# A change to a kernel

A Trainium2 kernel in Tile. Each change is traced through the code before it is run; then its result is given, and at the end why.

## The inputs

From the reference program:

~~~python
D_MODEL = 1024
BATCH = 1
SEQ = 1024
DEPTH = 2
GRID_W = 64
ROPE_THETA = 10000.0
Q_BLOCK = 128
EPS = 1e-6
GQA_HEADS = 8
GQA_KV_HEADS = 2
GQA_GROUP = GQA_HEADS // GQA_KV_HEADS
GQA_HEAD_DIM = D_MODEL // 16
GQA_Q_W = GQA_HEADS * GQA_HEAD_DIM
GQA_KV_W = GQA_KV_HEADS * GQA_HEAD_DIM
MLA_HEADS = 8
MLA_NOPE_DIM = D_MODEL // 16
MLA_ROPE_DIM = D_MODEL // 32
MLA_V_DIM = D_MODEL // 16
MLA_QK_DIM = MLA_NOPE_DIM + MLA_ROPE_DIM
MLA_Q_RANK = (3 * D_MODEL) // 8
MLA_KV_RANK = D_MODEL // 4
MLA_OUT_W = MLA_HEADS * MLA_V_DIM
D_FF = 4 * D_MODEL
SPLIT_SIZES = (GQA_Q_W, GQA_KV_W, GQA_KV_W, MLA_Q_RANK, MLA_KV_RANK, MLA_ROPE_DIM, 2 * D_MODEL)
IN_W = sum(SPLIT_SIZES)
SPLIT_POINTS = [int(v) for v in np.cumsum(SPLIT_SIZES)[:-1]]
kernel_name = "hybrid_gqa_mla_sandwich_encoder"
_drawn_inputs = setup_inputs
def setup_inputs(seed: int = 0) -> dict:
    key = jax.random.key(seed)
    ks = jax.random.split(key, 20)
    f32 = jnp.float32
    def w(k, fan_in, fan_out):
        return jax.random.normal(k, (DEPTH, fan_in, fan_out), f32) * fan_in ** -0.5
    def gain(k, n):
        return 1.0 + 0.05 * jax.random.normal(k, (DEPTH, n), f32)
    return {
        "x": jax.random.normal(ks[0], (BATCH, SEQ, D_MODEL), f32),
        "w_in": w(ks[1], D_MODEL, IN_W),
        "b_gate": 0.1 * jax.random.normal(ks[2], (DEPTH, 2 * D_MODEL), f32),
        "q_norm_g": gain(ks[3], GQA_HEAD_DIM),
        "k_norm_g": gain(ks[4], GQA_HEAD_DIM),
        "q_a_norm_g": gain(ks[5], MLA_Q_RANK),
        "kv_a_norm_g": gain(ks[6], MLA_KV_RANK),
        "w_q_up": w(ks[7], MLA_Q_RANK, MLA_HEADS * MLA_QK_DIM),
        "w_kv_up": w(ks[8], MLA_KV_RANK, MLA_HEADS * (MLA_NOPE_DIM + MLA_V_DIM)),
        "w_branch_a": w(ks[9], GQA_Q_W, D_MODEL),
        "w_branch_b": w(ks[10], MLA_OUT_W, D_MODEL),
        "w_o": w(ks[11], D_MODEL, D_MODEL),
        "w_ffn_up": w(ks[12], D_MODEL, D_FF),
        "w_ffn_down": w(ks[13], D_FF, D_MODEL),
        "pre_mix_g": gain(ks[14], D_MODEL),
        "post_mix_g": gain(ks[15], D_MODEL),
        "pre_ffn_g": gain(ks[16], D_MODEL),
        "post_ffn_g": gain(ks[17], D_MODEL),
    }
def setup_inputs(seed=0):
    import zlib
    import numpy as np
    out = dict(_drawn_inputs(seed))
    spreads = {}
    factors = {'k_norm_g': 2.802, 'q_a_norm_g': 4.168}
    for name, (base, spread) in spreads.items():
        noise = np.random.default_rng([zlib.crc32(name.encode()), seed]).standard_normal(out[name].shape)
        drawn = base * np.exp(spread * noise) if base else spread * noise
        out[name] = __import__('jax').numpy.asarray(drawn.astype(out[name].dtype))
    for name, factor in factors.items():
        out[name] = (out[name] * factor).astype(out[name].dtype)
    return out
~~~

## The kernel

This version passes the check below. Parts that the changes do not touch are left out, as marked.

~~~python
import math
from contextlib import ExitStack
import concourse.bass as bass
import concourse.tile as tile
from concourse import mybir
from concourse.masks import make_identity
from concourse._compat import with_exitstack
F16 = mybir.dt.float16
F32 = mybir.dt.float32
I32 = mybir.dt.int32
AF = mybir.ActivationFunctionType
ALU = mybir.AluOpType
AX = mybir.AxisListType
PSUM = bass.MemoryType.PSUM
DRAM = bass.MemoryType.DRAM
EPS = 1e-6
# ... lines 17 to 19 left out
NM = 30
NPT = 6
NP = 4
NST = 2
NW = 4
# ... lines 25 to 34 left out
):
    nc = tc.nc
    V, S, G, TE, SY = nc.vector, nc.scalar, nc.gpsimd, nc.tensor, nc.sync
    depth = w_in.shape[0]
    D = 1024
    sb = ctx.enter_context(tc.tile_pool(name="sb", bufs=1))
    ps = ctx.enter_context(tc.tile_pool(name="ps", bufs=1, space=PSUM))
    dr = ctx.enter_context(tc.tile_pool(name="dr", bufs=1, space=DRAM))
    cnt = [0]
    def nm(s):
        cnt[0] += 1
        return f"{s}_{cnt[0]}"
    def mt(shape, dt=F16):
        return sb.tile(shape, dt, tag="m", name=nm("m"), bufs=NM)
    def ptt(shape, dt=F16):
        return sb.tile(shape, dt, tag="pt", name=nm("pt"), bufs=NPT)
    def wt(shape, dt=F16):
        return sb.tile(shape, dt, tag="w", name=nm("w"), bufs=NW)
    def wk(shape=(128, 1024), dt=F32):
        return sb.tile(list(shape), dt, tag="p", name=nm("p"), bufs=NP)
    def gt(shape, dt=F32):
# ... lines 56 to 76 stand in the diff
    V.memset(ones, 1.0)
    cosb = sb.tile([128, 8, 32], F32, tag="cosb", name="cosb")
    sinb = sb.tile([128, 8, 32], F32, tag="sinb", name="sinb")
    SY.dma_start(out=cosb, in_=cos_b.rearrange("(b p) d -> p b d", p=128))
    SY.dma_start(out=sinb, in_=sin_b.rearrange("(b p) d -> p b d", p=128))
    def ts(o, i, s1, op0, s2=None, op1=None, e=V):
        if op1 is None:
            e.tensor_scalar(out=o, in0=i, scalar1=s1, scalar2=None, op0=op0)
        else:
            e.tensor_scalar(out=o, in0=i, scalar1=s1, scalar2=s2, op0=op0, op1=op1)
    def tt(o, a, b, op, e=V):
        e.tensor_tensor(out=o, in0=a, in1=b, op=op)
    def mul(o, a, b, e=V):
        tt(o, a, b, ALU.mult, e)
    def sub(o, a, b, e=V):
        tt(o, a, b, ALU.subtract, e)
    def add(o, a, b, e=V):
        tt(o, a, b, ALU.add, e)
    def stt(o, a, s, b, op0, op1):
        V.scalar_tensor_tensor(out=o, in0=a, scalar=s, in1=b, op0=op0, op1=op1)
    def act(o, i, f=AF.Copy, **k):
        S.activation(o, i, f, **k)
    def pow2(b2, n, s, inv):
        t = sm(n, I32)
        ts(t, b2.bitcast(I32), 24, ALU.logical_shift_right)
        if s is not None:
            ts(s.bitcast(I32), t, -8388608.0, ALU.mult, 204.0 * 8388608.0, ALU.add)
        if inv is not None:
            ts(inv.bitcast(I32), t, 8388608.0, ALU.mult, 50.0 * 8388608.0, ALU.add)
    def rsqrt(v, n, scale=None):
# ... lines 107 to 123 left out
        if n == 1:
            ts(p, p, h, ALU.mult, 1.875, ALU.add)
        else:
            mul(p, p, h)
            ts(p, p, 1.875, ALU.add)
        if scale is None:
            mul(y2, y1, p)
        else:
            stt(y2, p, scale, y1, ALU.mult, ALU.mult)
# ... lines 133 to 161 stand in the diff
        res = []
        for _ in wprep_steps(blocks, alloc, res):
            pass
        return res
    def load_gain(gd, n, alloc=mt):
        g = alloc([128, n], F32)
        SY.dma_start(out=g, in_=gd.unsqueeze(0).broadcast_to([128, n]))
        return g
    def gain_b2(g, n, k):
        m, b = sm(), lay(1)
        V.tensor_reduce(out=m, in_=g, axis=AX.X, op=ALU.max, apply_absolute_value=True)
        mul(b, m, m)
        ts(b, b, float(k), ALU.mult)
        return b
    def transposes(src, n, w=128):
        tp = psB()
        for i in range(n):
            TE.transpose(tp[:w, i, :], src[:, i * w : (i + 1) * w], ident)
        return tp
    def utiles():
        return {(kh, th, hl): mt([128, 4, 512]) for th in range(2) for kh in range(2) for hl in range(2)}
    def rstd(srcs, k):
        n = len(srcs)
        ss, v = sm(n), sm(n)
# ... lines 186 to 189 left out
    def prenorm(tb0, xts, uns, g, su, U):
# ... lines 191 to 193 left out
        for i in range(n):
# ... lines 195 to 198 left out
            for kh in range(2):
                tp = transposes(un[:, kh * 512 : (kh + 1) * 512], 4)
# ... lines 201 to 203 left out
    def postnorm(tb0, srcs, g, xsrc, xdst, e):
# ... lines 205 to 210 left out
        for i, t in enumerate(srcs):
            stt(t, t, r[:, i : i + 1], g, ALU.mult, ALU.mult)
            add(t, t, xts[i], e)
            SY.dma_start(out=xdst[(tb0 + i) * 128 : (tb0 + i + 1) * 128, :], in_=t)
        return xts
    def kview(w, k0, nk, c0, n):
        return w[k0 * 128 : (k0 + nk) * 128, c0 : c0 + n].rearrange("(k p) n -> p k n", p=128)
    def mm3(o, lh, ll, rh, rl, first, last):
        TE.matmul(o, lh, rh, start=first, stop=False)
        TE.matmul(o, lh, rl, start=False, stop=False)
        TE.matmul(o, ll, rh, start=False, stop=last)
    x1 = [dr.tile([1024, D], F32, tag=f"x1{i}", name=f"x1{i}") for i in range(depth)]
# ... lines 223 to 229 stand in the diff
        SY.dma_start(out=g2[:, 0, :], in_=q_norm_g[l].unsqueeze(0).broadcast_to([128, 64]))
        SY.dma_start(out=g2[:, 1, :], in_=k_norm_g[l].unsqueeze(0).broadcast_to([128, 64]))
        cs = mt([128, 2, 8, 64], F32)
# ... lines 233 to 243 stand in the diff
            s_ = cs[:, 1].rearrange("p b (a h d) -> p b a h d", a=2, h=2)
            gg = g2[:, i, :].rearrange("p (a h d) -> p a h d", a=2, h=2)
# ... lines 246 to 382 stand in the diff
        TE.transpose(pd[:, :16], bg, ident[:16, :16])
        nbg = sb.tile([128, 16], F32, tag="nbg", name=nm("nbg"), bufs=1)
        V.tensor_copy(out=nbg, in_=pd[:, :16])
        gate_pos = [0]
        gate_live = {}
        NGM = 32 * 24
        def gate_matmuls(n):
            for _ in range(n):
                g, i = divmod(gate_pos[0], 24)
                nb, n2, th = g // 4, g // 2 % 2, g % 2
                wh, wl = wg[nb][0][0], wg[nb][1][0]
# ... lines 394 to 398 left out
                gate_pos[0] += 1
        gate_scale = {}
        def gate_out(g):
            nb, n, th = g // 4, g // 2, g % 2
            if nb not in gate_scale:
                gate_scale[nb] = lay(1)
                mul(gate_scale[nb], wg[nb][2], su_inv)
            e = gt([128, 512])
            act(e, gate_live.pop(g), AF.Identity, scale=gate_scale[nb], bias=nbg[:, n : n + 1])
# ... lines 408 to 414 stand in the diff
                for n in range(2):
                    oo = o[:, n * 512 : (n + 1) * 512]
# ... lines 417 to 422 stand in the diff
                q0 = (qb % 4) * 128
                qh_, ql_ = (QK[qb // 4, hl][:, i, q0 : q0 + 128] for hl in range(2))
                for n in range(2):
                    mm3(o[:, n * 512 : (n + 1) * 512], qh_, ql_, QK[n, 0][:, 2 + i, :], QK[n, 1][:, 2 + i, :], True, True)
            return f
        mla, wcache, prep = {}, {}, {}
        def mla_weights():
            w = []
            yield from wprep_steps([kview(w_kv_up[l], 0, 2, 0, 1024)], wt, w)
            (kvh,), (kvl,), kvinv, f2kv = w
            b2, b3 = sm(), sm()
            mul(b2, f2kv, b2ck)
            tt(b3, b2, b2kr, ALU.max)
# ... lines 436 to 446 stand in the diff
            (h,), (lo,), inv, f2 = w
            b2, s, iq, cq = sm(), lay(1), lay(1), lay(1)
# ... lines 449 to 463 stand in the diff
            qc, th, c0 = (pr % 2) * 192, tb // 4, (tb % 4) * 128
            pd = psD()
            for k in range(3):
                mm3(pd[:, :192], CQ[th, 0][:, k, c0 : c0 + 128], CQ[th, 1][:, k, c0 : c0 + 128],
                    wqh[:, k, qc : qc + 192], wql[:, k, qc : qc + 192], k == 0, k == 2)
            for k in range(2):
                mm3(pd[:, 192:448], CK[0][:, k, tb * 128 : (tb + 1) * 128], CK[1][:, k, tb * 128 : (tb + 1) * 128],
# ... lines 471 to 478 stand in the diff
            qk = w2[:, :384].rearrange("p (i d) -> p i d", d=96)
            act(qk[:, 0:2, :], pd[:, :192].rearrange("p (i d) -> p i d", d=96), AF.Copy, scale=cq)
            kv = pd[:, 192:448].rearrange("p (i d) -> p i d", d=128)
            act(qk[:, 2:4, 0:64], kv[:, :, 0:64], AF.Copy, scale=csk)
            vh = VB[:, 0, tb, :].rearrange("p (i d) -> p i d", d=64)
            act(vh, kv[:, :, 64:128], AF.Copy, scale=csv)
            stt(VB[:, 1, tb, :].rearrange("p (i d) -> p i d", d=64), kv[:, :, 64:128], csv, vh,
                ALU.mult, ALU.subtract)
            for i in range(2):
                ts(qk[:, 2 + i, 64:96], kro[:, tb, :], sk, ALU.mult, 1.0, ALU.mult, G)
            tmp = w2[:, 384:448].rearrange("p (i d) -> p i d", d=32)
            rope_b(qk[:, 0:2, 64:96], qk[:, 0:2, 64:96], tmp, tb, 2, G)
            prep[pr, tb] = qk
        def prep_trans(pr, tb):
            qk = prep.pop((pr, tb))
            QK = mla[pr][0]
            th, c0 = tb // 4, (tb % 4) * 128
            tp = psB()
            for i in range(4):
                TE.transpose(tp[:96, i, :], qk[:, i, :], ident)
            o = QK[th, 0][:, :, c0 : c0 + 128]
            act(o, tp[:96])
            sub(QK[th, 1][:, :, c0 : c0 + 128], tp[:96], o)
        YA = [[mt([128, 2, 1024]) for hl in range(2)] for i in range(2)]
        YB = []
        NU = 128
# ... lines 505 to 511 stand in the diff
            units.append(unit(u))
            pa = psA()
            units[u][0](pa)
            live[u] = pa
        def bias(u):
            nb = sm()
            V.tensor_scalar(out=gt([128, 1024], F16), in0=live[u], scalar1=units[u][1][:, 1:2], scalar2=None,
                            op0=ALU.mult, op1=ALU.min, accum_out=nb)
            live[u] = (live[u], nb)
        def expo(u):
            pa, nb = live[u]
# ... lines 523 to 531 left out
        def trans(u):
            P = live.pop(u)
            g, i, j = u // 4, units[u][7], units[u][8]
            if j == 0:
                PTs[g, i] = [ptt([128, 8, 256]) for hl in range(2)]
            ph, pl = PTs[g, i]
            tps = [transposes(P[:, hf * 512 : (hf + 1) * 512], 4) for hf in range(2)]
            for hf in range(2):
                act(ph[:, hf * 4 : hf * 4 + 4, j * 128 : (j + 1) * 128], tps[hf], AF.Copy, scale=PSC)
            def low():
                for hf in range(2):
                    stt(pl[:, hf * 4 : hf * 4 + 4, j * 128 : (j + 1) * 128], tps[hf], PSC,
                        ph[:, hf * 4 : hf * 4 + 4, j * 128 : (j + 1) * 128], ALU.mult, ALU.subtract)
            return low
        def av_part(g, part, pc):
            for c in range(part * 4, part * 4 + 4):
                for v, p in ((0, 0), (0, 1), (1, 0)):
                    for i in range(2):
                        VT, vc = units[g * 4 + 2 * i][2:4]
                        TE.matmul(pc[64 * i : 64 * i + 64, :256], VT[:, v, c, vc : vc + 64], PTs[g, i][p][:, c, :],
                                  start=(c == 0 and v == 0 and p == 0), stop=(c == 7 and v == 1))
            if part == 1:
                pend.append((g, pc))
        def av_out(g, pc):
            Y, pr, q2 = units[g * 4][4:7]
            o = Y[pr // 2][0][:, pr % 2, q2 * 256 : (q2 + 1) * 256]
# ... lines 558 to 601 stand in the diff
                    av_part(*av.pop(0))
# ... lines 603 to 621 stand in the diff
        sn = sinb[:, tb, :].rearrange("p (a e d) -> p a e d", a=2, e=2)
        for a in range(2):
            for e in range(2):
                mul(tr[:, :, a, e, :], rr[:, :, a, 1 - e, :],
                    sn[:, a, e, :].unsqueeze(1).to_broadcast([128, nh, 8]), e_)
        mul(o, r, cosb[:, tb, :].unsqueeze(1).to_broadcast([128, nh, 32]), e_)
        add(o, o, tmp, e_)
# ... lines 629 to 639 stand in the diff
        for _ in wo_weights(l, 1, wo[1]):
            pass
        ws = []
        for (h, lo, inv, _), iv in zip(mw[0], (ivA, ivB)):
            c = lay(1)
            mul(c, inv, iv)
            ws.append((h, lo, c))
        res = []
        for th in range(2):
            mf = [mt([128, 2, 512], F32) for _ in range(4)]
            ms = sm(8)
            for n in range(8):
# ... lines 652 to 655 left out
                pa = psA()
                for i, Y in ((0, YA), (1, YB)):
                    wh, wl, c = ws[i]
# ... lines 659 to 684 left out
        for tb in range(8):
# ... lines 686 to 705 left out
    def ffn(l, U, su_inv, wup0, wnext, tail):
        NCH = 8
        acc = [None] * 8
        st = {}
        wup, wdn = {0: wup0, 1: [up_weights(l, 1, b, wt) for b in range(2)]}, {}
        wdn[0] = down_weights(l, 0)
        def up(ch):
# ... lines 713 to 741 left out
            HT = [[mt([128, 2, 1024]) for hl in range(2)] for i in range(2)]
# ... lines 743 to 747 left out
        def down(ch):
# ... lines 749 to 754 left out
            for tb in range(8):
                pa = psA()
                for k in range(4):
                    hh, hl = (HT[k // 2][e][:, k % 2, tb * 128 : (tb + 1) * 128] for e in range(2))
# ... lines 759 to 772 left out
        for ch in range(1, NCH):
            up(ch)
            down(ch - 1)
        down(NCH - 1)
    def gain_scale(gd):
        g = load_gain(gd, D)
        b2 = gain_b2(g, D, D)
        s, inv = lay(1), lay(1)
        pow2(b2, 1, s, inv)
# ... lines 782 to 803 stand in the diff
        Uf = utiles()
        wup0 = [up_weights(l, 0, b, mt) for b in range(2)]
        out_proj(l, res, wo, gm, xcur, gp, sf, Uf)
        last = l == depth - 1
        nxt = {}
# ... lines 809 to 815 stand in the diff
            uns = postnorm(tb, a, hold["gpost"], x1[l], x2[l], G if tb < 6 else V)
            if not last:
                prenorm(tb, a, uns, hold["gain"][0], hold["gain"][2], nxt)
        ffn(l, Uf, sf_inv, wup0, ffn_next, tail)
        if not last:
            U, w1 = nxt, hold["w1"]
            _, b2u, su, su_inv = hold["gain"]
        xcur = x2[l]
_INS = ['x', 'w_in', 'b_gate', 'q_norm_g', 'k_norm_g', 'q_a_norm_g', 'kv_a_norm_g',
        'w_q_up', 'w_kv_up', 'w_branch_a', 'w_branch_b', 'w_o', 'w_ffn_up', 'w_ffn_down',
        'pre_mix_g', 'post_mix_g', 'pre_ffn_g', 'post_ffn_g']
def _rope_tables(seq, rot, grid_w=64, theta=10000.0):
# ... lines 828 to 832 left out
    inv = np.float32(theta) ** (-np.arange(0, half, 2, dtype=np.float32) / np.float32(half))
# ... lines 834 to 838 left out
def kernel(**inputs):
# ... lines 840 to 846 left out
    def put(name, a):
        arrays[f"in_{name}_dram"] = a
        args.append(nc.dram_tensor(f"in_{name}_dram", a.shape, _mybir.dt.from_np(a.dtype), kind="ExternalInput").ap())
# ... lines 850 to 852 left out
    cb, sb_ = _rope_tables(1024, 32)
# ... lines 854 to 860 left out
~~~

## The check

Each version is built for the chip and then run in the instruction-level simulator with its race detector on. The run must end, and the outputs must be finite and agree with the reference within bounds. A version can fail by a data race, a semaphore race, a deadlock, NaN or inf, wrong values, a read of memory that it has not written, or a refusal by the build. The simulator fills memory that was never written with NaN and refuses most reads of bytes that still belong to an earlier tile. Tile gives a tile its slot at its first write; tiles of one tag take their slots in the order in which the code first writes them, while other ready work may be reordered; a deadlock over slots is found when the kernel is built.

## Change 1, to the kernel above

~~~diff
--- before.py
+++ after.py
@@ -56,21 +56,20 @@
         return sb.tile(shape, dt, tag="g", name=nm("g"), bufs=NG)
     def sm(n=1, dt=F32):
         if n <= 4:
-            return sb.tile([128, 4], dt, tag="sm", name=nm("sm"), bufs=40)[:, :n]
-        return sb.tile([128, 16], dt, tag="sm16", name=nm("sm16"), bufs=8)[:, :n]
+            return sb.tile([128, 4], dt, tag="sm", name=nm("sm"), bufs=28)[:, :n]
+        return sb.tile([128, 16], dt, tag="sm16", name=nm("sm16"), bufs=7)[:, :n]
     def sc(n=1):
         assert n <= 4
-        return sb.tile([128, 4], F32, tag="sc", name=nm("sc"), bufs=16)[:, :n]
+        return sb.tile([128, 4], F32, tag="sc", name=nm("sc"), bufs=8)[:, :n]
     def lay(n):
-        return sb.tile([128, 4], F32, tag="lay", name=nm("lay"), bufs=48)[:, :n]
+        return sb.tile([128, 4], F32, tag="lay", name=nm("lay"), bufs=32)[:, :n]
     def psA(cols=1024):
         return ps.tile([128, 1024], F32, tag="A", name=nm("A"), bufs=2)[:, :cols]
     def psB():
-        return ps.tile([128, 4, 128], F32, tag="B", name=nm("B"), bufs=2)
+        return ps.tile([128, 4, 128], F32, tag="B", name=nm("B"), bufs=4)
     def psC():
-        return ps.tile([128, 512], F32, tag="C", name=nm("C"), bufs=1)
-    def psD():
-        return ps.tile([128, 512], F32, tag="D", name=nm("D"), bufs=1)
+        return psB().rearrange("p a b -> p (a b)")
+    psD = psC
     ident = sb.tile([128, 128], F32, tag="ident", name="ident")
     make_identity(nc, ident)
     ones = sb.tile([128, 128], F32, tag="ones", name="ones")
@@ -133,29 +132,45 @@
         return y2
     def bcast(ap, n):
         return ap.to_broadcast([128, n])
-    def wprep_steps(blocks, alloc, res):
+    def wprep_steps(blocks, alloc, res, cut=1):
         nb = len(blocks)
-        fs = lay(nb)
-        sts, hs, ls = [], [], []
-        for i, b in enumerate(blocks):
+        hs, ls, parts = [], [], []
+        def flat(t):
+            return t.rearrange("p k n -> p (k n)")
+        fs = sm(nb * cut)
+        sts = []
+        for b in blocks:
             _, nk, n = b.shape
-            st = sb.tile([128, 2048], F32, tag="st", name=nm("st"), bufs=NST)
-            st = st[:, : nk * n].rearrange("p (k n) -> p k n", n=n)
-            SY.dma_start(out=st, in_=b)
+            sts.append(sb.tile([128, 2048], F32, tag="st", name=nm("st"), bufs=NST)[:, : nk * n])
+            SY.dma_start(out=sts[-1].rearrange("p (k n) -> p k n", n=n), in_=b)
+        yield 1
+        for b, st in zip(blocks, sts):
+            _, nk, n = b.shape
             h, lo = alloc([128, nk, n]), alloc([128, nk, n])
-            act(h, st, AF.Square, accum_out=fs[:, i : i + 1])
-            sts.append(st), hs.append(h), ls.append(lo)
-            yield 1
+            hs.append(h), ls.append(lo)
+            m = nk * n // cut
+            for j in range(cut):
+                p = slice(j * m, j * m + m)
+                i = len(parts)
+                parts.append((st[:, p], flat(h)[:, p], flat(lo)[:, p]))
+                act(parts[i][1], parts[i][0], AF.Square, accum_out=fs[:, i : i + 1])
+                yield 1
+        f1 = fs
+        if nb * cut > 1:
+            f1 = sm()
+            V.tensor_reduce(out=f1, in_=fs, axis=AX.X, op=ALU.add)
         pd = psB()[:, 0, :]
-        for i in range(nb):
-            TE.matmul(pd[:, 0:1], ones, fs[:, i : i + 1], start=(i == 0), stop=(i == nb - 1))
+        TE.matmul(pd[:, 0:1], ones, f1, start=True, stop=True)
         f2, s, inv = lay(1), lay(1), lay(1)
         V.tensor_copy(out=f2, in_=pd[:, 0:1])
         pow2(f2, 1, s, inv)
         res += [hs, ls, inv, f2]
         yield 1
-        for st, h, lo in zip(sts, hs, ls):
-            act(h, st, AF.Copy, scale=s)
+        for st, h, lo in parts:
+            if cut > 1:
+                ts(h, st, s, ALU.mult, 1.0, ALU.mult, G)
+            else:
+                act(h, st, AF.Copy, scale=s)
             stt(lo, st, s, h, ALU.mult, ALU.subtract)
             yield 1
     def wprep(blocks, alloc):
@@ -223,7 +238,8 @@
     x2 = [dr.tile([1024, D], F32, tag=f"x2{i}", name=f"x2{i}") for i in range(depth - 1)] + [out]
     gates_d = [dr.tile([16, 128, 1024], F32, tag=f"gd{i}", name=f"gd{i}") for i in range(depth)]
     def mix_weights(l):
-        return [wprep([kview(w_in[l], 0, 8, cb * 256, 256)], wt) for cb in range(2)]
+        w = [[], []]
+        return w, [wprep_steps([kview(w_in[l], 0, 8, c, 256)], wt, r) for c, r in zip((512, 0), w)]
     def mixer(l, U, su_inv, b2u, w1, wnext):
         wi = w_in[l]
         g2 = mt([128, 2, 64], F32)
@@ -233,11 +249,11 @@
         SY.dma_start(out=cs[:, 0], in_=cos_a.rearrange("(b p) d -> p b d", p=128))
         SY.dma_start(out=cs[:, 1], in_=sin_a.rearrange("(b p) d -> p b d", p=128))
         tabs = []
-        sqk, iqk = lay(2), lay(2)
+        sk, iqk = lay(1), lay(1)
+        b2gq, b2gk = (gain_b2(g2[:, i, :], 64, k) for i, k in enumerate((1, 64)))
+        pow2(b2gk, 1, sk, iqk)
+        ts(g2[:, 1, :], g2[:, 1, :], sk, ALU.mult)
         for i in range(2):
-            b2 = gain_b2(g2[:, i, :], 64, 64)
-            pow2(b2, 1, sqk[:, i : i + 1], iqk[:, i : i + 1])
-            ts(g2[:, i, :], g2[:, i, :], sqk[:, i : i + 1], ALU.mult)
             tb_ = mt([128, 2, 8, 64], F32)
             mul(tb_[:, 0], cs[:, 0], g2[:, i, :].unsqueeze(1).to_broadcast([128, 8, 64]))
             o = tb_[:, 1].rearrange("p b (a h d) -> p b a h d", a=2, h=2)
@@ -246,137 +262,169 @@
             for h in range(2):
                 mul(o[:, :, :, h, :], s_[:, :, :, h, :], gg[:, :, 1 - h, :].unsqueeze(1).to_broadcast([128, 8, 2, 16]))
             tabs.append(tb_)
-        kapA = lay(2)
-        mul(kapA[:, 0:1], iqk[:, 0:1], iqk[:, 1:2])
-        ts(kapA[:, 1:2], kapA[:, 0:1], -0.125, ALU.mult)
-        ts(kapA[:, 0:1], kapA[:, 0:1], 0.125, ALU.mult)
-        Q = {}
-        KHH = KLL = VA = None
+        U0 = [[U[k // 4, th, 0] for k in range(8)] for th in range(2)]
+        U1 = [[U[k // 4, th, 1] for k in range(8)] for th in range(2)]
+        def proj(pa, tb, wh, wl):
+            th, c0 = tb // 4, (tb % 4) * 128
+            for k in range(8):
+                mm3(pa, U0[th][k][:, k % 4, c0 : c0 + 128], U1[th][k][:, k % 4, c0 : c0 + 128],
+                    wh(k), wl(k), k == 0, k == 7)
+        def rope_a(z, b_, tab, tbs, nh):
+            q6 = z.rearrange("p t (h a e d) -> p t h a e d", h=nh, a=2, e=2)
+            b6 = b_.rearrange("p t (h a e d) -> p t h a e d", h=nh, a=2, e=2)
+            n = tbs.stop - tbs.start
+            sn = tab[:, 1, tbs, :].rearrange("p t (a e d) -> p t a e d", a=2, e=2)
+            for a in range(2):
+                for e in range(2):
+                    mul(b6[:, :, :, a, e, :], q6[:, :, :, a, 1 - e, :],
+                        sn[:, :, a, e, :].unsqueeze(2).to_broadcast([128, n, nh, 16]), G)
+            q4 = z.rearrange("p t (h d) -> p t h d", d=64)
+            mul(q4, q4, tab[:, 0, tbs, :].unsqueeze(2).to_broadcast([128, n, nh, 64]))
+        def twice(z, b_, nh):
+            qd = gt([128, nh, 2, 64])
+            z, b_ = (t.rearrange("p (h d) -> p h d", d=64) for t in (z, b_))
+            add(qd[:, :, 0, :], z, b_)
+            add(qd[:, :, 1, :], z, b_, G)
+            return qd.rearrange("p h e d -> p (h e d)")
+        (wkvh,), (wkvl,), winv, f2 = w1[0]
+        wq, wkv = [], []
+        steps_q = wprep_steps([kview(wi, 4 * i, 4, 768, 384) for i in range(2)], ptt, wq)
+        steps_kv = wprep_steps([kview(wi, 4 * i, 4, 1152, 288) for i in range(2)], mt, wkv)
+        KHH, KLL = mt([128, 2, 1024]), mt([128, 2, 1024])
+        VA = mt([128, 2, 8, 128])
         ivA = lay(1)
-        wg = []
-        for cb in range(3):
-            (wh,), (wl,), winv, f2 = w1[cb]
-            if cb == 1:
-                wq = wprep([kview(wi, 4 * i, 4, 768, 384) for i in range(2)], ptt)
-            elif cb == 2:
-                wkv = wprep([kview(wi, 4 * i, 4, 1152, 288) for i in range(2)], mt)
-            c = sc()
-            mul(c, winv, su_inv)
-            nh = 4 if cb < 2 else 2
-            n = nh * 64
-            tab = tabs[0] if cb < 2 else tabs[1]
-            if cb < 2:
-                for th in range(2):
-                    Q[cb, th] = mt([128, 4, 512])
-            else:
-                KHH, KLL = mt([128, 2, 1024]), mt([128, 2, 1024])
-                VA = mt([128, 2, 8, 128])
-                b2, sv, cv = sm(), sc(), sc()
-                mul(b2, f2, b2u)
-                pow2(b2, 1, sv, ivA)
-                mul(cv, c, sv)
-            for th in range(2):
-                z, b_ = wk([128, 4, n]), wk([128, 4, n])
-                for t in range(4):
-                    tb, c0 = th * 4 + t, t * 128
-                    pa = psA(256)
-                    for k in range(8):
-                        mm3(pa, U[k // 4, th, 0][:, k % 4, c0 : c0 + 128], U[k // 4, th, 1][:, k % 4, c0 : c0 + 128],
-                            wh[:, k, :], wl[:, k, :], k == 0, k == 7)
-                    act(z[:, t, :], pa[:, :n], AF.Copy, scale=c)
-                    if cb == 2:
-                        act(VA[:, 0, tb, :], pa[:, 128:256], AF.Copy, scale=cv)
-                        stt(VA[:, 1, tb, :], pa[:, 128:256], cv, VA[:, 0, tb, :], ALU.mult, ALU.subtract)
-                hh = 4 * nh
-                act(b_, z, AF.Square)
-                ss, v = sm(hh), sm(hh)
-                V.tensor_reduce(out=ss, in_=b_.rearrange("p t (h d) -> p (t h) d", d=64), axis=AX.X, op=ALU.add)
-                ts(v, ss, 1.0 / 64, ALU.mult, EPS, ALU.add)
-                r = rsqrt(v, hh)
-                q3 = z.rearrange("p t (h d) -> p (t h) d", d=64)
-                mul(q3, q3, r.unsqueeze(2).to_broadcast([128, hh, 64]))
-                q6 = z.rearrange("p t (h a e d) -> p t h a e d", h=nh, a=2, e=2)
-                b6 = b_.rearrange("p t (h a e d) -> p t h a e d", h=nh, a=2, e=2)
-                sn = tab[:, 1, th * 4 : th * 4 + 4, :].rearrange("p t (a e d) -> p t a e d", a=2, e=2)
-                for a in range(2):
-                    for e in range(2):
-                        mul(b6[:, :, :, a, e, :], q6[:, :, :, a, 1 - e, :],
-                            sn[:, :, a, e, :].unsqueeze(2).to_broadcast([128, 4, nh, 16]))
-                q4 = z.rearrange("p t (h d) -> p t h d", d=64)
-                b4 = b_.rearrange("p t (h d) -> p t h d", d=64)
-                mul(q4, q4, tab[:, 0, th * 4 : th * 4 + 4, :].unsqueeze(2).to_broadcast([128, 4, nh, 64]))
-                for t in range(4):
-                    tb, c0 = th * 4 + t, t * 128
-                    qd = gt([128, nh, 2, 64])
-                    add(qd[:, :, 0, :], q4[:, t], b4[:, t])
-                    add(qd[:, :, 1, :], q4[:, t], b4[:, t], G)
-                    tp = transposes(qd.rearrange("p h e d -> p (h e d)"), nh)
-                    if cb < 2:
-                        o = Q[cb, th][:, :, c0 : c0 + 128]
-                        act(o, tp)
-                        sub(o[64:128], tp[64:128], o[64:128])
-                    else:
-                        o = KHH[:, :, tb * 128 : (tb + 1) * 128]
-                        act(o, tp[:, :2, :])
-                        sub(KLL[:, :, tb * 128 : (tb + 1) * 128], tp[:, :2, :], o)
-            if cb == 0:
-                w1.append(wprep([kview(wi, 0, 8, 512, 256)], wt))
-            else:
-                wg.append(wprep([kview(wi, 0, 8, 1440 + (cb - 1) * 256, 256)], wt))
+        c, b2, sv, cv = sc(), sm(), sc(), sc()
+        mul(c, winv, su_inv)
+        mul(b2, f2, b2u)
+        pow2(b2, 1, sv, ivA)
+        mul(cv, c, sv)
+        for th in range(2):
+            z, b_ = wk([128, 4, 128]), wk([128, 4, 128])
+            for t in range(4):
+                tb = th * 4 + t
+                pa = psA(256)
+                proj(pa, tb, lambda k: wkvh[:, k, :], lambda k: wkvl[:, k, :])
+                act(z[:, t, :], pa[:, :128], AF.Copy, scale=c)
+                act(VA[:, 0, tb, :], pa[:, 128:256], AF.Copy, scale=cv)
+                stt(VA[:, 1, tb, :], pa[:, 128:256], cv, VA[:, 0, tb, :], ALU.mult, ALU.subtract)
+            for _ in (steps_q, steps_kv)[th]:
+                pass
+            act(b_, z, AF.Square)
+            ss, v = sm(8), sm(8)
+            V.tensor_reduce(out=ss, in_=b_.rearrange("p t (h d) -> p (t h) d", d=64), axis=AX.X, op=ALU.add)
+            ts(v, ss, 1.0 / 64, ALU.mult, EPS, ALU.add)
+            r = rsqrt(v, 8)
+            q3 = z.rearrange("p t (h d) -> p (t h) d", d=64)
+            mul(q3, q3, r.unsqueeze(2).to_broadcast([128, 8, 64]))
+            rope_a(z, b_, tabs[1], slice(th * 4, th * 4 + 4), 2)
+            for t in range(4):
+                tb = th * 4 + t
+                tp = transposes(twice(z[:, t], b_[:, t], 2), 2)
+                o = KHH[:, :, tb * 128 : (tb + 1) * 128]
+                act(o, tp[:, :2, :])
+                sub(KLL[:, :, tb * 128 : (tb + 1) * 128], tp[:, :2, :], o)
         gqk = mt([128, 640], F32)
         SY.dma_start(out=gqk[:, :384], in_=q_a_norm_g[l].unsqueeze(0).broadcast_to([128, 384]))
         SY.dma_start(out=gqk[:, 384:], in_=kv_a_norm_g[l].unsqueeze(0).broadcast_to([128, 256]))
         b2cq, b2ck = gain_b2(gqk[:, :384], 384, 384), gain_b2(gqk[:, 384:], 256, 256)
-        scq, icq, sck, ick = lay(1), lay(1), lay(1), lay(1)
-        pow2(b2cq, 1, scq, icq)
-        pow2(b2ck, 1, sck, ick)
-        qh, ql, qinv, _ = wq
+        qh, ql, qinv, f2q = wq
         kh_, kl_, kinv, f2kr = wkv
-        b2kr = lay(1)
+        b2kr, icq, ick = lay(1), lay(1), lay(1)
+        c2, cs2, b2, s = sc(2), sc(2), sm(2), sm(2)
         mul(b2kr, f2kr, b2u)
-        c2, cs2 = sc(2), sc(2)
-        mul(c2[:, 0:1], qinv, su_inv)
-        mul(c2[:, 1:2], kinv, su_inv)
-        mul(cs2[:, 0:1], c2[:, 0:1], scq)
-        mul(cs2[:, 1:2], c2[:, 1:2], sck)
+        for i, (g_, f2, inv, ic, k) in enumerate(((b2cq, f2q, qinv, icq, 384), (b2ck, f2kr, kinv, ick, 256))):
+            mul(b2[:, i : i + 1], f2, b2u)
+            mul(b2[:, i : i + 1], b2[:, i : i + 1], g_)
+            ts(b2[:, i : i + 1], b2[:, i : i + 1], 1.0 / k, ALU.mult)
+            pow2(b2[:, i : i + 1], 1, s[:, i : i + 1], ic)
+            mul(c2[:, i : i + 1], inv, su_inv)
+        mul(cs2, c2, s)
         CQ = {(th, hl): mt([128, 3, 512]) for th in range(2) for hl in range(2)}
         CK = [mt([128, 2, 1024]) for hl in range(2)]
         kro = sb.tile([128, 8, 32], F32, tag="kro", name=nm("kro"))
-        for th in range(2):
-            cns = []
-            ss, v = sm(8), sm(8)
-            for t in range(4):
-                tb, c0 = th * 4 + t, t * 128
-                pa = psA()
-                for k in range(8):
-                    uh = U[k // 4, th, 0][:, k % 4, c0 : c0 + 128]
-                    ul = U[k // 4, th, 1][:, k % 4, c0 : c0 + 128]
-                    mm3(pa[:, :384], uh, ul, qh[k // 4][:, k % 4, :], ql[k // 4][:, k % 4, :], k == 0, k == 7)
-                    mm3(pa[:, 512:800], uh, ul, kh_[k // 4][:, k % 4, :], kl_[k // 4][:, k % 4, :], k == 0, k == 7)
-                cn = wk()
-                cns.append(cn)
-                act(cn[:, 704:960], pa[:, 512:768], AF.Square, scale=c2[:, 1:2], accum_out=ss[:, 4 + t : 5 + t])
-                act(cn[:, :384], pa[:, :384], AF.Square, scale=c2[:, 0:1], accum_out=ss[:, t : t + 1])
-                ts(cn[:, :384], pa[:, :384], cs2[:, 0:1], ALU.mult)
-                act(cn[:, 384:640], pa[:, 512:768], AF.Copy, scale=cs2[:, 1:2])
-                act(cn[:, 640:672], pa[:, 768:800], AF.Copy, scale=c2[:, 1:2])
-                rope_b(kro[:, tb, :].unsqueeze(1), cn[:, 640:672].unsqueeze(1), cn[:, 672:704].unsqueeze(1), tb, 1, G)
-            ts(v[:, 0:4], ss[:, 0:4], 1.0 / 384, ALU.mult, EPS, ALU.add)
-            ts(v[:, 4:8], ss[:, 4:8], 1.0 / 256, ALU.mult, EPS, ALU.add)
-            r = rsqrt(v, 8)
-            for t in range(4):
-                tb, c0 = th * 4 + t, t * 128
-                cn = cns[t]
-                stt(cn[:, :384], cn[:, :384], r[:, t : t + 1], gqk[:, :384], ALU.mult, ALU.mult)
-                stt(cn[:, 384:640], cn[:, 384:640], r[:, 4 + t : 5 + t], gqk[:, 384:], ALU.mult, ALU.mult)
-                tp = transposes(cn[:, :384], 3)
-                o = CQ[th, 0][:, :, c0 : c0 + 128]
-                act(o, tp[:, :3, :])
-                sub(CQ[th, 1][:, :, c0 : c0 + 128], tp[:, :3, :], o)
-                tp = transposes(cn[:, 384:640], 2)
-                o = CK[0][:, :, tb * 128 : (tb + 1) * 128]
-                act(o, tp[:, :2, :])
-                sub(CK[1][:, :, tb * 128 : (tb + 1) * 128], tp[:, :2, :], o)
+        ssc = sm(16)
+        for tb in range(8):
+            th, c0 = tb // 4, (tb % 4) * 128
+            pa = psA()
+            proj(pa[:, :384], tb, lambda k: qh[k // 4][:, k % 4, :], lambda k: ql[k // 4][:, k % 4, :])
+            proj(pa[:, 512:800], tb, lambda k: kh_[k // 4][:, k % 4, :], lambda k: kl_[k // 4][:, k % 4, :])
+            cn = wk()
+            stt(cn[:, :384], pa[:, :384], cs2[:, 0:1], gqk[:, :384], ALU.mult, ALU.mult)
+            stt(cn[:, 384:640], pa[:, 512:768], cs2[:, 1:2], gqk[:, 384:], ALU.mult, ALU.mult)
+            act(cn[:, 640:672], pa[:, 768:800], AF.Copy, scale=c2[:, 1:2])
+            sq = gt([128, 1024], F16)
+            act(sq[:, :384], pa[:, :384], AF.Square, scale=c2[:, 0:1], accum_out=ssc[:, tb : tb + 1])
+            act(sq[:, 384:640], pa[:, 512:768], AF.Square, scale=c2[:, 1:2], accum_out=ssc[:, 8 + tb : 9 + tb])
+            rope_b(kro[:, tb, :].unsqueeze(1), cn[:, 640:672].unsqueeze(1), cn[:, 672:704].unsqueeze(1), tb, 1, G)
+            for o0, n, dst in ((0, 3, [CQ[th, hl][:, :, c0 : c0 + 128] for hl in range(2)]),
+                               (384, 2, [CK[hl][:, :, tb * 128 : (tb + 1) * 128] for hl in range(2)])):
+                tp = transposes(cn[:, o0 : o0 + n * 128], n)
+                act(dst[0], tp[:, :n, :])
+                sub(dst[1], tp[:, :n, :], dst[0])
+        vc = sm(16)
+        ts(vc[:, :8], ssc[:, :8], 1.0 / 384, ALU.mult, EPS, ALU.add)
+        ts(vc[:, 8:], ssc[:, 8:], 1.0 / 256, ALU.mult, EPS, ALU.add)
+        rc = sb.tile([128, 16], F32, tag="rc", name=nm("rc"))
+        rsc = sb.tile([128, 4, 8], F32, tag="rsc", name=nm("rsc"))
+        V.tensor_copy(out=rc, in_=rsqrt(vc, 16))
+        Q, wg, q_live, q_c, q_ss = {}, [], {}, {}, {}
+        kq = sb.tile([128, 2, 2, 16, 2], F32, tag="kq", name=nm("kq"))
+        def q_mm(cb, tb):
+            (wh,), (wl,), inv, f2 = w1[1 + cb]
+            if tb == 0:
+                Q[cb, 0], Q[cb, 1] = mt([128, 4, 512]), mt([128, 4, 512])
+                b2, s, iq = sm(), sm(), lay(1)
+                mul(b2, f2, b2u)
+                mul(b2, b2, b2gq)
+                pow2(b2, 1, s, iq)
+                c, cz, kp = lay(1), lay(1), lay(1)
+                mul(c, inv, su_inv)
+                mul(cz, c, s)
+                mul(kp, iq, iqk)
+                ts(kp, kp, 0.125, ALU.mult)
+                q_c[cb] = c, cz, kp
+            pa = psB().rearrange("p a b -> p (a b)")[:, :256]
+            proj(pa, tb, lambda k: wh[:, k, :], lambda k: wl[:, k, :])
+            q_live[cb, tb] = pa
+        def q_evac(cb, tb):
+            pa = q_live[cb, tb]
+            c, cz, _ = q_c[cb]
+            if tb % 4 == 0:
+                q_ss[cb, tb // 4] = sm(16)
+            zz = gt([128, 2, 1, 256])
+            z, b_ = zz[:, 0], zz[:, 1]
+            act(b_[:, 0, :], pa, AF.Square, scale=c)
+            act(z[:, 0, :], pa, AF.Copy, scale=cz)
+            V.tensor_reduce(out=q_ss[cb, tb // 4][:, (tb % 4) * 4 : (tb % 4) * 4 + 4],
+                            in_=b_[:, 0, :].rearrange("p (h d) -> p h d", d=64), axis=AX.X, op=ALU.add)
+            rope_a(z, b_, tabs[0], slice(tb, tb + 1), 4)
+            q_live[cb, tb] = twice(z[:, 0], b_[:, 0], 4)
+        def q_trans(cb, tb):
+            c0 = (tb % 4) * 128
+            tp = transposes(q_live.pop((cb, tb)), 4)
+            o = Q[cb, tb // 4][:, :, c0 : c0 + 128]
+            act(o, tp)
+            sub(o[64:128], tp[64:128], o[64:128])
+        def q_kappa(cb, th):
+            v = sm(16)
+            ts(v, q_ss.pop((cb, th)), 1.0 / 64, ALU.mult, EPS, ALU.add)
+            r = rsqrt(v, 16)
+            ts(kq[:, cb, th, :, 0], r, q_c[cb][2], ALU.mult)
+            ts(kq[:, cb, th, :, 1], kq[:, cb, th, :, 0], -1.0, ALU.mult)
+        def in_weights(c, res):
+            return wprep_steps([kview(wi, 0, 8, c, 256)], wt, res)
+        for tb in range(8):
+            q_mm(0, tb)
+            q_evac(0, tb)
+            q_trans(0, tb)
+            if tb % 4 == 3:
+                q_kappa(0, tb // 4)
+        w1.append([])
+        for _ in in_weights(256, w1[2]):
+            pass
+        wg.append([])
+        for _ in in_weights(1440, wg[0]):
+            pass
         bg = gt([16, 128])
         SY.dma_start(out=bg, in_=b_gate[l].rearrange("(n p) -> n p", p=128))
         pd = psD()
@@ -408,7 +456,7 @@
             SY.dma_start(out=gates_d[l][n, :, th * 512 : (th + 1) * 512], in_=e)
         def gate_weights(nb):
             wg.append([])
-            yield from wprep_steps([kview(wi, 0, 8, 1440 + nb * 256, 256)], wt, wg[nb])
+            yield from in_weights(1440 + nb * 256, wg[nb])
         def qkA(h, qb):
             def f(o):
                 st = Q[h // 4, qb // 4][:, h % 4, (qb % 4) * 128 : (qb % 4 + 1) * 128]
@@ -417,6 +465,8 @@
                     TE.matmul(oo, st, KHH[:, h // 4, n * 512 : (n + 1) * 512], start=True, stop=False)
                     TE.matmul(oo, st, KLL[:, h // 4, n * 512 : (n + 1) * 512], start=False, stop=True)
             return f
+        def kapA(h, qb):
+            return kq[:, h // 4, qb // 4, (qb % 4) * 4 + h % 4, :]
         def qkB(pr, i, qb):
             def f(o):
                 QK = mla[pr][0]
@@ -436,11 +486,11 @@
             sk, ik, sv, iv = lay(1), lay(1), lay(1), lay(1)
             pow2(b3, 1, sk, ik)
             pow2(b2, 1, sv, iv)
-            ckv, csk, csv = lay(1), lay(1), lay(1)
+            ckv = lay(1)
             mul(ckv, kvinv, ick)
-            mul(csk, ckv, sk)
-            mul(csv, ckv, sv)
-            wcache["kv"] = (kvh, kvl, sk, ik, csk, csv, iv)
+            for i, s in ((2, sk), (3, sv)):
+                ts(rsc[:, i, :], rc[:, 8:], ckv, ALU.mult, s, ALU.mult)
+            wcache["kv"] = (kvh, kvl, sk, ik, iv)
         def mla_qweights(i):
             w = []
             yield from wprep_steps([kview(w_q_up[l], 0, 3, i * 384, 384)], wt, w)
@@ -449,15 +499,15 @@
             mul(b2, f2, b2cq)
             pow2(b2, 1, s, iq)
             mul(cq, inv, icq)
-            mul(cq, cq, s)
+            ts(rsc[:, i, :], rc[:, :8], cq, ALU.mult, s, ALU.mult)
             kap = lay(2)
             mul(kap[:, 0:1], iq, wcache["kv"][3])
             ts(kap[:, 1:2], kap[:, 0:1], -1.0 / math.sqrt(96.0), ALU.mult)
             ts(kap[:, 0:1], kap[:, 0:1], 1.0 / math.sqrt(96.0), ALU.mult)
-            wcache["q", i] = (h, lo, cq, kap)
+            wcache["q", i] = (h, lo, kap)
         def prep_mm(pr, tb):
             kvh, kvl = wcache["kv"][:2]
-            wqh, wql, _, kap = wcache["q", pr // 2]
+            wqh, wql, kap = wcache["q", pr // 2]
             if tb == 0:
                 QK = {(th, hl): mt([96, 4, 512]) for th in range(2) for hl in range(2)}
                 mla[pr] = (QK, mt([128, 2, 8, 128]), kap)
@@ -471,8 +521,8 @@
                     kvh[:, k, pr * 256 : (pr + 1) * 256], kvl[:, k, pr * 256 : (pr + 1) * 256], k == 0, k == 1)
             prep[pr, tb] = pd
         def prep_evac(pr, tb):
-            _, _, sk, _, csk, csv, _ = wcache["kv"]
-            cq = wcache["q", pr // 2][2]
+            sk = wcache["kv"][2]
+            cq, csk, csv = (rsc[:, i, tb : tb + 1] for i in (pr // 2, 2, 3))
             VB = mla[pr][1]
             pd = prep[pr, tb]
             w2 = gt([128, 512])
@@ -505,7 +555,7 @@
         def unit(u):
             pr, q2, i, j = u // 16 % 4, u // 4 % 4, u // 2 % 2, u % 2
             if u < 64:
-                return qkA(2 * pr + i, 2 * q2 + j), kapA, VA, (pr // 2) * 64, YA, pr, q2, i, j
+                return qkA(2 * pr + i, 2 * q2 + j), kapA(2 * pr + i, 2 * q2 + j), VA, (pr // 2) * 64, YA, pr, q2, i, j
             return qkB(pr, i, 2 * q2 + j), mla[pr][2], mla[pr][1], i * 64, YB, pr, q2, i, j
         units, live, PTs, av, pend = [], {}, {}, [], []
         def scores(u):
@@ -558,44 +608,47 @@
             act(o, pc[:, :256], AF.Copy, scale=1.0 / PSC)
             stt(Y[pr // 2][1][:, pr % 2, q2 * 256 : (q2 + 1) * 256], pc[:, :256], 1.0 / PSC, o,
                 ALU.mult, ALU.subtract)
-        GS, TS = 47, 3
+        GS, TS, NQ = 46, 3, 8
+        WN, CUT, ADV = (80, 106, 106), (2, 2, 2), 2
         preps = {}
         for pr, s0 in ((0, 53), (1, 66), (2, 82), (3, 98)):
             for tb in range(8):
                 preps[s0 + tb] = (pr, tb)
-        wtasks = {43: mla_weights, 48: lambda: mla_qweights(0), 76: lambda: mla_qweights(1), 107: wnext}
-        for nb in range(2, 8):
-            wtasks[(nb - 1) * 96 * GS // NGM + 1] = lambda nb=nb: gate_weights(nb)
+        wtasks = {42: mla_weights, 46: lambda: mla_qweights(0), 75: lambda: mla_qweights(1), }
+        for nb in range(1, 8):
+            wtasks[NQ + (nb - 1) * 96 * (GS - NQ) // NGM - 4 * (nb == 1)] = lambda nb=nb: gate_weights(nb)
         running = []
         with tc.manual_schedule(engines=ENGINES):
             scores(0)
             for s_ in range(NU + TS + 2):
-                want = min(NGM, NGM * (s_ + 1) // GS) - gate_pos[0]
+                want = min(NGM, max(0, NGM * (s_ + 1 - NQ) // (GS - NQ))) - gate_pos[0]
                 left = 24 - gate_pos[0] % 24
                 ended = None
                 if 0 < left <= want:
                     ended = gate_pos[0] // 24
                     gate_matmuls(left)
                     want -= left
-                low = trans(s_ - TS) if 0 <= s_ - TS < NU else None
+                if ended is not None:
+                    gate_out(ended)
                 if s_ < NU:
                     bias(s_)
+                if s_ - 1 in preps:
+                    prep_evac(*preps[s_ - 1])
+                if 0 <= s_ - 1 < 8:
+                    q_evac(1, s_ - 1)
+                if s_ - 3 in (3, 7):
+                    q_kappa(1, (s_ - 3) // 4)
+                low = trans(s_ - TS) if 0 <= s_ - TS < NU else None
+                if low:
+                    low()
                 if 0 <= s_ - 1 < NU:
                     norm(s_ - 1)
-                if low:
-                    low()
-                if ended is not None:
-                    gate_out(ended)
                 while pend:
                     av_out(*pend.pop())
-                if s_ - 1 in preps:
-                    prep_evac(*preps[s_ - 1])
                 if s_ < NU:
                     expo(s_)
                 if s_ + 1 < NU:
                     scores(s_ + 1)
-                if s_ - 2 in preps:
-                    prep_trans(*preps[s_ - 2])
                 if s_ == 63:
                     YB += [[mt([128, 2, 1024]) for hl in range(2)] for i in range(2)]
                 if av:
@@ -603,19 +656,27 @@
                 if low and (s_ - TS) % 4 == 3:
                     pc = psC()
                     av += [((s_ - TS) // 4, part, pc) for part in range(2)]
+                if s_ - 2 in preps:
+                    prep_trans(*preps[s_ - 2])
+                if 0 <= s_ - 2 < 8:
+                    q_trans(1, s_ - 2)
                 gate_matmuls(want)
+                if s_ < 8:
+                    q_mm(1, s_)
                 if s_ in preps:
                     prep_mm(*preps[s_])
                 if s_ in wtasks:
                     running.append(wtasks[s_]())
-                if running and next(running[0], 0) == 0:
-                    running.pop(0)
+                running += [wnext[i](CUT[i]) for i in range(3) if s_ == WN[i]]
+                for _ in range(ADV if s_ > WN[1] else 1):
+                    if running and next(running[0], 0) == 0:
+                        running.pop(0)
             while pend:
                 av_out(*pend.pop())
             for r in running:
                 for _ in r:
                     pass
-        return YA, ivA, YB, wcache["kv"][6]
+        return YA, ivA, YB, wcache["kv"][4]
     def rope_b(o, r, tmp, tb, nh, e_=V):
         rr = r.rearrange("p h (a e d) -> p h a e d", a=2, e=2)
         tr = tmp.rearrange("p h (a e d) -> p h a e d", a=2, e=2)
@@ -629,11 +690,10 @@
     def mid_weights(l, hold):
         ws, wo = [[], []], [[]]
         hold["mid"] = (ws, wo)
-        for i, w in enumerate((w_branch_a, w_branch_b)):
-            yield from wprep_steps([kview(w[l], 2 * i, 2, 0, 1024) for i in range(2)], mt, ws[i])
-        yield from wo_weights(l, 0, wo[0])
-    def wo_weights(l, n, res):
-        return wprep_steps([kview(w_o[l], 4 * i, 4, n * 512, 512) for i in range(2)], (wt, ptt)[n], res)
+        return [lambda cut, w=w, r=r: wprep_steps([kview(w[l], 2 * i, 2, 0, 1024) for i in range(2)], mt, r, cut)
+                for w, r in ((w_branch_a, ws[0]), (w_branch_b, ws[1]))] + [lambda cut: wo_weights(l, 0, wo[0], cut)]
+    def wo_weights(l, n, res, cut=1):
+        return wprep_steps([kview(w_o[l], 4 * i, 4, n * 512, 512) for i in range(2)], (wt, ptt)[n], res, cut)
     def branches(l, YA, ivA, YB, ivB, mw):
         wo = mw[1]
         wo.append([])
@@ -782,22 +842,21 @@
         return g, b2, s, inv
     g, b2u, su, su_inv = gain_scale(pre_mix_g[0])
     U = utiles()
-    w1 = None
+    w1, w1s = mix_weights(0)
     for t4 in range(2):
         xts = []
         for tb in range(t4 * 4, t4 * 4 + 4):
             xt = wk()
             SY.dma_start(out=xt, in_=x[0, tb * 128 : (tb + 1) * 128, :])
             xts.append(xt)
-        if w1 is None:
-            w1 = mix_weights(0)
+        next(w1s[t4])
         prenorm(t4 * 4, xts, xts, g, su, U)
+        for _ in w1s[t4]:
+            pass
     xcur = x[0]
     for l in range(depth):
         hold = {}
-        def mid(l=l, hold=hold):
-            return mid_weights(l, hold)
-        YA, ivA, YB, ivB = mixer(l, U, su_inv, b2u, w1, mid)
+        YA, ivA, YB, ivB = mixer(l, U, su_inv, b2u, w1, mid_weights(l, hold))
         res, wo = branches(l, YA, ivA, YB, ivB, hold["mid"])
         gp, _, sf, sf_inv = gain_scale(pre_ffn_g[l])
         gm = load_gain(post_mix_g[l], D)
@@ -809,7 +868,10 @@
         def ffn_next(l=l, last=last, hold=hold, nxt=nxt):
             hold["gpost"] = load_gain(post_ffn_g[l], D)
             if not last:
-                hold["w1"] = mix_weights(l + 1)
+                hold["w1"], w1s = mix_weights(l + 1)
+                for w in w1s:
+                    for _ in w:
+                        pass
                 hold["gain"] = gain_scale(pre_mix_g[l + 1])
                 nxt.update(utiles())
         def tail(tb, a, l=l, last=last, hold=hold, nxt=nxt):
~~~

### Trace

1. Hunks in order.
 - Pools: sm 40→28, sm16 8→7, sc 16→8, lay 48→32. PSUM tag B 2→4, and tags C and D become views of B.
 - `wprep_steps`: DMAs of all blocks come first, then a yield, then squares into h, one matmul, and optional cutting with GpSimd casts.
 - `mix_weights` returns lists and generators, column 512 first.
 - `mixer`: K/V first, q norm moved into a per-row factor `kq`, new `q_mm`, `q_evac`, `q_trans`, `q_kappa`; MLA norms kept in `rc` and `rsc`.
 - `kapA` becomes a function; the kv and q caches lose entries.
 - Main loop: new order, GS=46, NQ=8, the second q block in trips 0 to 7, and new `wtasks`.
 - `mid_weights`, prologue and `ffn_next` are adapted to generators.

2. PSUM space. A has 2 tiles of 4 KiB, which is 4 banks; B has 4 tiles of 2 KiB, which is 4 banks. That is 8 of 8, and the two old single-buffer tags are gone. It fits exactly.

3. Can four B slots stall the loop? `pc` is first written at trip 7, finished at 8 and evacuated at 9. One gate tile can also be open, and `trans` takes two. Gates begin at trip 8, since `NGM * (s_ + 1 - NQ)` is 0 at trip 7, and the q tiles are evacuated by `q_evac(1, 7)` before the transposes of trip 8. The maximum there is gate + pc + 2 = 4, and `low()` comes before `prep_trans` or `q_trans`. This holds in the loop as ordered.

4. New names and indices. `w1[0]` is column 512 (K/V) and `w1[1]` column 0. `w1.append([])` gives `w1[2]`, filled by `in_weights(256, w1[2])`, and `q_mm(1, tb)` reads `w1[1 + cb]`, the same list. In `q_ss`, columns are (tb%4)*4+h; `kapA` reads (qb%4)*4+h%4 under cb=h//4 and th=qb//4, which match. Head 4 is first scored as unit 32, and `q_kappa(1, 1)` runs at trip 10, so `kq` is written first.

5. Values. q is scaled by `cz` = c·s without its norm; `kp` = iq·iqk·0.125 and r restore it per row. In `rsc`, entries 0 and 1 carry the q norm with cq and s, entries 2 and 3 the kv norm with sk and sv, read per `tb`. Each scale appears once. The MLA squares use c2 without s, so EPS enters at the true scale.

6. Operands. `ts(h, st, s, ALU.mult, 1.0, ALU.mult, G)` touches only SBUF, and so do the `rope_a` products on GpSimd. The Trainium skill (PSUM) bars GpSimd from PSUM, and that rule does not touch these. `fs = sm(nb * cut)` has at most 4 columns, all written before the reduce. `zz` and `qd` are 2 KiB per partition, equal to the [128, 512] fp32 user of tag g.

7. Tag w: `NW = 4`. Who holds its slots when the loop starts? `w1[0]` and `w1[1]` take two each. Their last readers are the K/V projections and `q_mm(0, 7)`, both written before `in_weights(256, w1[2])` or `in_weights(1440, wg[0])` needs the slot. Those two then take all four slots: `w1[2]` h and lo, `wg[0]` h and lo. steps_q uses `ptt` and steps_kv uses `mt`, so neither changes the count.

8. When are these released? `w1[2]` is read by `if s_ < 8: q_mm(1, s_)`, last at trip 7. `wg[0]` is read by gate matmuls 0 to 95. At trip 11 the target is 768·4//38 = 80; at trip 12 it is 768·5//38 = 101. So `wg[0]` is last read at trip 12.

9. When does the next claimant write? The key for nb=1 is `NQ + 0 - 4` = 4. At trip 4 `running` is empty, so the task is appended and advanced at once: the new `wprep_steps` issues only the DMA into `st`. At trip 5 the second advance runs `act(parts[i][1], parts[i][0], AF.Square, ...)`, with parts[i][1] being h from `wt`. That is the first write of a fifth w tile, on ScalarE, while `w1[2]` still has readers at trips 6 and 7 and `wg[0]` until 12.

10. Does ScalarE merely wait, or does the wait close a loop? The code is inside `tc.manual_schedule(engines=ENGINES)`; the ENGINES list is left out, so ScalarE in it is an inference from its use. In written order ScalarE then stops at trip 5 until TensorE finishes `q_mm(1, 7)`. Under that order nothing behind the Square passes it.

11. TensorE from there. At trip 6 it runs two transposes for `trans(3)`, into two B slots. The tile of `q_mm(1, 5)` holds a third, because `q_evac(1, 5)` begins with ScalarE activations written at trip 6, behind the stuck Square. `q_trans(1, 4)` takes the fourth, and its evacuation by `act(o, tp)` is behind the Square too. `trans(3)`'s tiles need `act(ph...)` at trip 6, also behind. So `q_mm(1, 6)` finds no B slot, and `q_mm(1, 7)` comes after it. The cycle: Square waits for a w slot, the slot for `q_mm(1, 7)`, that for B evacuations, those for Square.

12. Would the un-shifted key collide as well? For nb=2 the key is 8+4 = 12, so h is written at trip 13, after `wg[0]` ends at 12. For nb=1 without the −4, h would be written at trip 9, after `w1[2]` ends at 7. Only the shifted entry meets a full tag.

13. Other capacity checks. The m tag is at most 30: around trip 82 at most YA 4, YB 4, CQ 4, CK 2, one leftover VB, two pairs at 5, branch weights 4, total 29. Lay stays far below 32 with only the persistent scales alive. The rsqrt lines that decide sm16's peak are left out.

14. Forecast. The first thing met should be the slot cycle over tag w at trips 5 to 7 of the first layer's loop, found when the kernel is built. It rests on manual order covering ScalarE; nothing else found fails before it.

Verdict before the run: it deadlocks (chance of passing: 10 in 100).

### Result

The version deadlocked.

~~~text
DeadlockException: Deadlock detected!
Tile st_588_3228 (needed by I-3229, InstDMACopy from kernel.py::145) is waiting for a slot of tag 'st' of pool 'sb' (bufs=2); all of that tag's slots are held by st_397_2219, st_523_2892.
Tile w_413_2296 (needed by I-2298, InstActivation from kernel.py::97) is waiting for a slot of tag 'w' of pool 'sb' (bufs=4); all of that tag's slots are held by w_311_1858, w_312_1859, w_320_1876, w_321_1877.
Tile B_435_2369 (needed by I-2370, InstMatmult from kernel.py::234) is waiting for a slot of tag 'B' of pool 'ps' (bufs=4); all of that tag's slots are held by B_412_2271, B_427_2336, B_428_2341, B_434_2362.
If the tiles on a line above must be live at the same time, raise bufs= for their tag or give some of them another tag.
  line 919, in kernel: with _tile.TileContext(nc, **TC_ARGS) as tc:
~~~

## Trying a fix

Step 9 found it: `w_413` is the Square's tile for `wg[1]`; `w_311`, `w_312` are `w1[2]`, `w_320`, `w_321` are `wg[0]`. The key must be 6 or 7: 8 delays later queued tasks until `wg[5]` is cast after its first read, at trip 31.

~~~diff
--- before.py
+++ after.py
@@ -617,5 +617,5 @@
         wtasks = {42: mla_weights, 46: lambda: mla_qweights(0), 75: lambda: mla_qweights(1), }
         for nb in range(1, 8):
-            wtasks[NQ + (nb - 1) * 96 * (GS - NQ) // NGM - 4 * (nb == 1)] = lambda nb=nb: gate_weights(nb)
+            wtasks[NQ + (nb - 1) * 96 * (GS - NQ) // NGM - (nb == 1)] = lambda nb=nb: gate_weights(nb)
         running = []
         with tc.manual_schedule(engines=ENGINES):
~~~

With key 7 the Square is written at trip 8, after `q_mm(1, 7)`, and takes a slot of `w1[2]`. The cast follows at trip 10, before the read at trip 12, and the queue is empty at 11, so `wg[2]` starts at 12 as before. The B tile moves to trip 9, beside one gate tile, with `pc` evacuated. The remaining risk is a hidden later fault in slots or left-out lines; it weighs moderately. Chance of passing: 83 in 100.

The patched version passed the check.

The run passed, so key 7 removes the cycle for the check; nothing ran on a chip. The patch cures the fault and gives up three of the four trips of early start. "The key must be 6 or 7" is true only while the queue loop stays as printed: letting a task start in the trip that pops a finished one would be another place to mend. Key 6 and the argument against key 8 were not tested.

## Why change 1 failed

The rule is the message's: a tile waits while all its tag's slots are held. Written order adds that a write waiting for a slot must not stand, on its engine, before work that the slot's last reader needs.

Before the change, `wg[0]` and `wg[1]` were prepared and all GQA query projections were done ahead of the loop. The first task, `gate_weights(2)`, had key 6, and the old `wprep_steps` issued the DMA and the Square in its first step, so its Square came at trip 6, after `wg[0]`'s last read at trip 5.

On a chip. The build stops while the instructions are being ordered, so no program exists and nothing reaches a chip.

The trace in hindsight. The forecast was right, and steps 8 to 11 decided it.

Step 12 tests nb 1 and 2 for slots; for nb 3 to 7 the Squares fall at trips 18, 23, 28, 33 and 38, after the last reads of the tiles they replace at 17, 22, 26, 31 and 36. It does not test whether weights are cast in time. With the printed queue loop and the un-shifted key, the cast of `wg[5]` would be written at trip 31, behind its first matmuls; the patched version writes it at trip 30.

Step 10 rested on the left-out `ENGINES`; the result makes ScalarE's written order likely. Step 3 assumed that the left-out lines of `gate_matmuls` take one B tile, and step 13 leaves `rsqrt` open. The patched version passed, so neither hides a failure there, though no count is confirmed.

To carry over. When a task that writes new tiles is moved in a manually ordered loop, compare the trip of its first write into a full tag with the trip of the last read of each tile holding that tag, then see whether those reads need any work, such as an evacuation, queued behind that write on its engine. Then follow the queue to the last task and check that each result is written before its first read.
